# A change to a kernel

A Trainium2 kernel in Tile for eight cores. Each change is traced through the code before it is run; then its result is given, and at the end why.

## The reference

~~~python
import jax, jax.numpy as jnp
from jax import lax
import numpy as np
D_MODEL = 2048
BATCH = 1
SEQ = 256
DEPTH = 1
CHUNK = 64
N_LEFT_CHUNKS = 8
BAND = (N_LEFT_CHUNKS + 1) * CHUNK
ATT_WIDTH = D_MODEL // 2
ATT_HEADS = 8
ATT_HEAD_DIM = ATT_WIDTH // ATT_HEADS
MAX_REL = 128
REL_SIZE = 2 * MAX_REL + 1
GRN_WIDTH = D_MODEL - ATT_WIDTH
GRN_HEADS = 8
GRN_KEY_DIM = GRN_WIDTH // GRN_HEADS
GRN_VAL_DIM = GRN_WIDTH // GRN_HEADS
MIX_WIDTH = ATT_WIDTH + GRN_WIDTH
IN_COLS = 3 * ATT_WIDTH + 4 * GRN_WIDTH
D_FF = -(-8 * D_MODEL // (3 * 256)) * 256
EPS = 1e-6
kernel_name = "hybrid_chunk_attn_hgrn2_block"
def rmsnorm(x, gain):
    xf = x.astype(jnp.float32)
    y = xf * lax.rsqrt(jnp.mean(xf * xf, axis=-1, keepdims=True) + EPS)
    return (y * gain.astype(jnp.float32)).astype(x.dtype)
def chunk_band_attention(q, k, v, rel_bias):
    B, S, H, Dh = q.shape
    n_chunks = S // CHUNK
    qc = q.reshape(B, n_chunks, CHUNK, H, Dh)
    pad = ((0, 0), (N_LEFT_CHUNKS * CHUNK, 0), (0, 0), (0, 0))
    kp = jnp.pad(k, pad).reshape(B, n_chunks + N_LEFT_CHUNKS, CHUNK, H, Dh)
    vp = jnp.pad(v, pad).reshape(B, n_chunks + N_LEFT_CHUNKS, CHUNK, H, Dh)
    band_idx = jnp.arange(n_chunks)[:, None] + jnp.arange(N_LEFT_CHUNKS + 1)[None, :]
    kb = kp[:, band_idx].reshape(B, n_chunks, BAND, H, Dh)
    vb = vp[:, band_idx].reshape(B, n_chunks, BAND, H, Dh)
    scores = jnp.einsum('bcqhd,bckhd->bhcqk', qc, kb,
                        preferred_element_type=jnp.float32) * (Dh ** -0.5)
    dist = N_LEFT_CHUNKS * CHUNK + jnp.arange(CHUNK)[:, None] - jnp.arange(BAND)[None, :]
    rel_idx = jnp.clip(dist, -MAX_REL, MAX_REL) + MAX_REL
    bias = rel_bias.astype(jnp.float32)[:, rel_idx]
    scores = scores + bias[None, :, None]
    key_chunk = (jnp.arange(n_chunks)[:, None] - N_LEFT_CHUNKS
                 + jnp.arange(BAND)[None, :] // CHUNK)
    valid = key_chunk >= 0
    scores = jnp.where(valid[None, None, :, None, :], scores, jnp.finfo(jnp.float32).min)
    p = jax.nn.softmax(scores, axis=-1).astype(v.dtype)
    out = jnp.einsum('bhcqk,bckhd->bcqhd', p, vb)
    return out.reshape(B, S, H, Dh)
def hgrn2_mixer(q_raw, f_raw, i_val, g_raw, lb, gnorm_gain):
    B, S, _ = q_raw.shape
    n_chunks = S // CHUNK
    dtype = q_raw.dtype
    q = jax.nn.silu(q_raw.astype(jnp.float32))
    lbf = lb.astype(jnp.float32)
    f = lbf + (1.0 - lbf) * jax.nn.sigmoid(f_raw.astype(jnp.float32))
    k = 1.0 - f
    shp_k = (B, n_chunks, CHUNK, GRN_HEADS, GRN_KEY_DIM)
    q = q.reshape(shp_k)
    k = k.reshape(shp_k)
    b = jnp.cumsum(jnp.log(f).reshape(shp_k), axis=2)
    b_last = b[:, :, -1:]
    v = i_val.astype(jnp.float32).reshape(B, n_chunks, CHUNK, GRN_HEADS, GRN_VAL_DIM)
    q_dec = q * jnp.exp(b)
    a = jnp.einsum('bcthk,bcshk->bchts', q_dec, k * jnp.exp(-b))
    causal = jnp.tril(jnp.ones((CHUNK, CHUNK), dtype=bool))
    a = jnp.where(causal, a, 0.0)
    o_intra = jnp.einsum('bchts,bcshv->bcthv', a, v)
    u = jnp.einsum('bcshk,bcshv->bchkv', k * jnp.exp(b_last - b), v)
    decay = jnp.exp(b_last[:, :, 0])
    def step(state, inp):
        u_c, d_c = inp
        return d_c[..., None] * state + u_c, state
    s0 = jnp.zeros((B, GRN_HEADS, GRN_KEY_DIM, GRN_VAL_DIM), jnp.float32)
    _, s_start = lax.scan(step, s0, (jnp.swapaxes(u, 0, 1), jnp.swapaxes(decay, 0, 1)))
    s_start = jnp.swapaxes(s_start, 0, 1)
    o_inter = jnp.einsum('bcthk,bchkv->bcthv', q_dec, s_start)
    o = (o_intra + o_inter).reshape(B, S, GRN_HEADS, GRN_VAL_DIM)
    o = o * lax.rsqrt(jnp.mean(o * o, axis=-1, keepdims=True) + EPS) * gnorm_gain.astype(jnp.float32)
    o = o.reshape(B, S, GRN_HEADS * GRN_VAL_DIM) * jax.nn.silu(g_raw.astype(jnp.float32))
    return o.astype(dtype)
def setup_float32(seed: int = 0) -> dict:
    key = jax.random.key(0)
    ks = jax.random.split(key, 16)
    f32 = jnp.float32
    x = jax.random.normal(ks[0], (BATCH, SEQ, D_MODEL), f32)
    norm1_gain = 1.0 + 0.02 * jax.random.normal(ks[1], (DEPTH, D_MODEL), f32)
    w_in = jax.random.normal(ks[2], (DEPTH, D_MODEL, IN_COLS), f32) * D_MODEL ** -0.5
    rel_bias = 0.1 * jax.random.normal(ks[3], (DEPTH, ATT_HEADS, REL_SIZE), f32)
    lower_bounds = 0.1 * jax.random.normal(ks[4], (DEPTH + 1, GRN_WIDTH), f32)
    grn_norm_gain = 1.0 + 0.02 * jax.random.normal(ks[5], (DEPTH, GRN_VAL_DIM), f32)
    attn_out_gain = 1.0 + 0.02 * jax.random.normal(ks[6], (DEPTH, ATT_WIDTH), f32)
    w_out = jax.random.normal(ks[7], (DEPTH, MIX_WIDTH, D_MODEL), f32) * MIX_WIDTH ** -0.5
    norm2_gain = 1.0 + 0.02 * jax.random.normal(ks[8], (DEPTH, D_MODEL), f32)
    w_gate = jax.random.normal(ks[9], (DEPTH, D_MODEL, D_FF), f32) * D_MODEL ** -0.5
    w_up = jax.random.normal(ks[10], (DEPTH, D_MODEL, D_FF), f32) * D_MODEL ** -0.5
    w_down = jax.random.normal(ks[11], (DEPTH, D_FF, D_MODEL), f32) * D_FF ** -0.5
    final_gain = 1.0 + 0.02 * jax.random.normal(ks[12], (D_MODEL,), f32)
    return {"x": x, "norm1_gain": norm1_gain, "w_in": w_in, "rel_bias": rel_bias,
            "lower_bounds": lower_bounds, "grn_norm_gain": grn_norm_gain,
            "attn_out_gain": attn_out_gain, "w_out": w_out, "norm2_gain": norm2_gain,
            "w_gate": w_gate, "w_up": w_up, "w_down": w_down, "final_gain": final_gain}
def reference_float32(x, norm1_gain, w_in, rel_bias, lower_bounds, grn_norm_gain, attn_out_gain,
              w_out, norm2_gain, w_gate, w_up, w_down, final_gain):
    B, S, _ = x.shape
    lb_all = jnp.cumsum(jax.nn.softmax(lower_bounds.astype(jnp.float32), axis=0), axis=0)
    for l in range(DEPTH):
        h = rmsnorm(x, norm1_gain[l])
        proj = h @ w_in[l]
        o1 = ATT_WIDTH
        q_a = proj[..., 0:o1].reshape(B, S, ATT_HEADS, ATT_HEAD_DIM)
        k_a = proj[..., o1:2 * o1].reshape(B, S, ATT_HEADS, ATT_HEAD_DIM)
        v_a = proj[..., 2 * o1:3 * o1].reshape(B, S, ATT_HEADS, ATT_HEAD_DIM)
        base = 3 * ATT_WIDTH
        q_r = proj[..., base:base + GRN_WIDTH]
        f_r = proj[..., base + GRN_WIDTH:base + 2 * GRN_WIDTH]
        i_r = proj[..., base + 2 * GRN_WIDTH:base + 3 * GRN_WIDTH]
        g_r = proj[..., base + 3 * GRN_WIDTH:base + 4 * GRN_WIDTH]
        attn = chunk_band_attention(q_a, k_a, v_a, rel_bias[l]).reshape(B, S, ATT_WIDTH)
        attn = rmsnorm(attn, attn_out_gain[l])
        rec = hgrn2_mixer(q_r, f_r, i_r, g_r, lb_all[l], grn_norm_gain[l])
        mixed = jnp.concatenate([attn, rec.astype(attn.dtype)], axis=-1)
        x = x + (mixed @ w_out[l]).astype(x.dtype)
        h2 = rmsnorm(x, norm2_gain[l])
        ff = jax.nn.silu(h2 @ w_gate[l]) * (h2 @ w_up[l])
        x = x + (ff @ w_down[l]).astype(x.dtype)
    return rmsnorm(x, final_gain)
_drawn_inputs = setup_float32
def setup_float32(seed=0):
    import zlib
    import numpy as np
    out = dict(_drawn_inputs(seed))
    spreads = {}
    factors = {'lower_bounds': 8.0,
     'grn_norm_gain': 6.814,
     'attn_out_gain': 4.566,
     'norm2_gain': 4.718,
     'final_gain': 2.903}
    for name, (base, spread) in spreads.items():
        noise = np.random.default_rng([zlib.crc32(name.encode()), seed]).standard_normal(out[name].shape)
        drawn = base * np.exp(spread * noise) if base else spread * noise
        out[name] = __import__('jax').numpy.asarray(drawn.astype(out[name].dtype))
    for name, factor in factors.items():
        out[name] = (out[name] * factor).astype(out[name].dtype)
    return out
def setup_inputs():
    return {k: jnp.asarray(v).astype(jnp.bfloat16) for k, v in setup_float32(0).items()}
def reference(**inputs):
    out = reference_float32(**{k: v.astype(jnp.float32) for k, v in inputs.items()})
    return jax.tree.map(lambda v: v.astype(jnp.bfloat16), out)
~~~

## The kernel

This version passes the check below. Parts that the changes do not touch are left out, as marked.

~~~python
import concourse.bass as bass
from concourse import mybir
BF = mybir.dt.bfloat16
F32 = mybir.dt.float32
U8 = mybir.dt.uint8
ACT = mybir.ActivationFunctionType
ALU = mybir.AluOpType
AXX = mybir.AxisListType.X
EPS = 1e-6
G8 = [list(range(8))]
A8 = ("core_a", "core_b", "hbm")
SCALE = 128 ** -0.5
# ... lines 13 to 25 left out
def kernel(tc, ins, outs):
    nc = tc.nc
    with tc.sbuf_pool(name="sb", bufs=1) as sb:
        with tc.manual_schedule():
            _body(tc, nc, ins, outs, sb)
def _body(tc, nc, ins, outs, sb):
    with tc.psum_pool(name="ps", bufs=1) as pp:
        _stages(tc, nc, ins, outs, sb, pp)
def _stages(tc, nc, ins, outs, sb, pp):
# ... lines 35 to 40 left out
    def T(name, shape, dt=BF, tag=None):
        return sb.tile(shape, dt, name=name, **({"tag": tag} if tag else {}))
    V, A, P, PE, SP = nc.vector, nc.scalar, nc.gpsimd, nc.tensor, nc.sync
    wm = T("wm", [128, 512])
    V.memset(wm[:].bitcast(F32), 0.0)
    def warm(n, wj=None):
        wb = bank(j=wj)
        for _ in range(n):
            PE.matmul(wb[:], lhsT=wm[:, 0:128], rhs=wm[:], start=True, stop=True)
    warm(5)
    inflight = []
    def load(out, in_, depth=4, after=(), eng=SP):
        i_ = eng.dma_start(out=out, in_=in_).ins
        deps = [d for d in after]
        if depth and len(inflight) >= depth:
            deps.append(inflight[-depth])
        for d in deps:
            tc.add_manual_dep(i_, d.name, SYNC, reason="load pacing")
        inflight.append(i_)
        return i_
    x = ins["x"][0]
    xs = T("xs", [128, 2, 2048])
    xsf = xs[:].rearrange("p h c -> p (h c)")
    xv = x.rearrange("(h p) c -> p h c", p=128)
    for c in range(4):
        load(xs[:, :, c * 512:(c + 1) * 512], xv[:, :, c * 512:(c + 1) * 512], depth=0)
    pid = SP.partition_id()
    par = pid % 2
    pr = pid // 2
    wv = ins["w_in"][0].rearrange("(k p) c -> p k c", p=128)
# ... lines 71 to 75 left out
    col = [SP.snap(tbase[r] + qoff[r]) for r in range(3)]
    gcol = SP.snap(pid * 128 + 6144)
    owncol = SP.snap(pid * 256)
    def load_win(r, k0, k1, **kw):
        load(win[r][:, k0:k1, :], wv[:, k0:k1, bass.ds(col[r], 256)], **kw)
    A.preload_act_table_set("natural_log_exp_and_others")
    g1r = T("g1r", [16, 128])
    A.dma_start(out=g1r[:], in_=ins["norm1_gain"][0].rearrange("(k p) -> k p", p=128))
    apid = A.partition_id()
    acol = A.snap((4096 - (apid % 2) * 1024) + ((apid // 2 + 3) % 4) * 256)
    for c in range(4):
        load(win[0][:, 4 * c:4 * c + 4, :], wv[:, 4 * c:4 * c + 4, bass.ds(acol, 256)], depth=0, eng=A)
    identf = T("identf", [128, 128], F32)
    P.memset(identf[:], 0.0)
    P.affine_select(out=identf[:], in_=identf[:], compare_op=ALU.not_equal, fill=1.0, base=0,
                    pattern=[[-1, 128]], channel_multiplier=1)
    ident = T("ident", [128, 128])
    V.tensor_copy(ident[:], identf[:])
    rext = nc.dram_tensor("rext", [512], BF)
    rb = ins["rel_bias"][0]
    P.dma_start(out=rext[0:257].rearrange("(o c) -> o c", o=1), in_=rb[0:1, 0:257])
    P.dma_start(out=rext[257:512].rearrange("(c o) -> c o", o=1), in_=rb[0:1, 256:257].broadcast_to([255, 1]))
    lbr = T("lbr", [128, 2])
    P.dma_start(out=lbr[:], in_=ins["lower_bounds"].rearrange("r p -> p r"))
    gn = T("gn", [128, 1])
    P.dma_start(out=gn[:], in_=ins["grn_norm_gain"].rearrange("o p -> p o"))
    ag = T("ag", [128, 1])
    P.dma_start(out=ag[:], in_=ins["attn_out_gain"].rearrange("o p -> p o"))
    g2 = T("g2", [128, 2])
    P.dma_start(out=g2[:], in_=ins["norm2_gain"][0].rearrange("(b p) -> p b", p=128))
    fg = T("fg", [128, 256])
    P.dma_start(out=fg[:], in_=ins["final_gain"][:].rearrange("(o c) -> o c", o=1).broadcast_to([128, 256]))
    anti = T("anti", [128, 128])
    P.memset(anti[:], 0.0)
    P.affine_select(out=anti[:], in_=anti[:], compare_op=ALU.not_equal, fill=1.0, base=-127,
                    pattern=[[1, 128]], channel_multiplier=1)
    cmf = T("cmf", [128, 128], F32)
    P.memset(cmf[:], 1.0)
    P.affine_select(out=cmf[:], in_=cmf[:], compare_op=ALU.is_ge, fill=0.0, base=0,
                    pattern=[[1, 128]], channel_multiplier=-1)
    ones = T("ones", [128, 128])
    V.memset(ones[:], 1.0)
    ones8 = T("ones8", [8, 128], F32)
    V.memset(ones8[:], 1.0)
    epsb = T("epsb", [128, 1], F32)
    V.memset(epsb[:], EPS)
    g1p = bank(BF)
    PE.transpose(g1p[:, 0:16], g1r[:], ident[0:16, 0:16])
    g1 = T("g1", [128, 16], F32)
    V.tensor_copy(g1[:], g1p[:, 0:16])
    sndb = T("sndb", [128, 3, 8, 256])
    rcvb = T("rcvb", [128, 3072], F32)
    snd = [sndb[:, 0], sndb[:, 0], sndb[:, 1]]
    rcv2 = [rcvb[:, 1024 * r:1024 * r + 1024].bitcast(BF).rearrange("p (s t) -> p s t", s=8) for r in range(2)]
    rcv = [rcv2[0], rcv2[0], rcv2[1]]
    for r in (0, 2):
        P.memset(snd[r].rearrange("p s t -> p (s t)").bitcast(F32), 0.0)
    hk = T("hk", [128, 2, 128])
    for b in range(2):
        src = rext[1 + 128 * b:1 + 128 * b + 128]
        P.dma_start(out=hk[:, b, :], in_=bass.AP(tensor=src.tensor, offset=src.offset, ap=[[1, 128], [1, 128]]))
    def rsqrt_mean(out, in_, n, tmp):
        p = out.shape[0]
        A.activation(tmp, in_, ACT.Ln, bias=epsb[0:p, :], scale=1.0 / n)
        A.activation(out, tmp, ACT.Exp, scale=-0.5)
    vpid = V.partition_id()
    vpr = vpid // 2
    vq = [V.snap(((vpr + 3 - r) % 4) * 2) for r in range(3)]
    ppid = P.partition_id()
    pp1 = P.snap(((ppid // 2 + 2) % 4) * 2)
    vp = [V.snap(((vpr + r + 1) % 4) * 2) for r in range(3)]
    xt = T("xt", [128, 16, 256])
    xo = T("xo", [128, 2, 2, 128], F32)
    junk = xo[:, 0].rearrange("p b t -> p (b t)").bitcast(BF)
    loc = [None] + [T(f"loc{r}", [128, 2, 256]) for r in (1, 2)]
    mx = [T(f"mx{h}", [128, 2, 128]) for h in range(2)]
    mall = [T(f"mall{h}", [128, 8, 2, 128]) for h in range(2)]
    sa = [T(f"sa{h}", [1, 128], F32) for h in range(2)]
    saall = [T(f"saall{h}", [8, 128], F32) for h in range(2)]
    x2g = [T(f"x2g{h}", [128, 2, 128]) for h in range(2)]
    h2b = T("h2b", [128, 2, 8, 2, 128])
    h2 = [h2b[:, h] for h in range(2)]
    sx = [T(f"sx{h}", [1, 128], F32) for h in range(2)]
    sxall = [T(f"sxall{h}", [8, 128], F32) for h in range(2)]
    sndf = sndb[:].rearrange("p r s t -> p (r s t)")
# ... lines 161 to 171 stand in the diff
    gv = ins["w_gate"][0].rearrange("(k p) c -> p k c", p=128)
    uv = ins["w_up"][0].rearrange("(k p) c -> p k c", p=128)
    wl = xsf[:, 0:2048].rearrange("p (k c) -> p k c", k=16)
    wd = winb[:].rearrange("p r k c -> p (r k c)").rearrange("p (r b c) -> p r b c", r=8, b=6)
    dv = ins["w_down"][0].rearrange("(r q) c -> r q c", q=704)
    def load_gu(c0, c1, **kw):
# ... lines 178 to 185 stand in the diff
            kw = {"rearrange": pattern} if a2a else {"repeat": pattern}
            inc = cc.remote_dma_broadcast_einops(dst, src, remote_sem=s, **kw)
            return (s, inc, dst)
        def recv(tok):
            cc.wait_inc(tok[0], tok[1], acquire=[tok[2]])
        ss1 = T("ss1", [128, 2, 4], F32)
        pj = [None] * 3
        def proj(r, k0, k1):
            if k0 == 0:
                pj[r] = bank()
            for k in range(k0, k1):
                for b in range(2):
                    PE.matmul(pj[r][:, b * 256:(b + 1) * 256], lhsT=win[r][:, k, b * 128:(b + 1) * 128],
                              rhs=xt[:, k, :], start=(k == 0 and b == 0), stop=(k == 15), skip_group_check=True)
        for c in range(4):
            pt = bank(BF)
            ptv = pt[:].rearrange("p (k h t) -> p k h t", k=4, h=2)
            for k in range(4):
# ... lines 204 to 221 stand in the diff
        rs1 = T("rs1", [128, 2], F32)
        s1t = T("s1t", [128, 2], F32)
        rsqrt_mean(rs1[:], s1[:], 2048, s1t[:])
        mq = T("mq", [1, 128])
        V.memset(mq[:], 0.0)
        V.memset(mq[:, 0:64], 1.0)
        mk = T("mk", [1, 128])
        V.memset(mk[:], 0.0)
        V.memset(mk[:, 64:128], -1e30)
        cm = T("cm", [128, 256], U8)
        for h in range(2):
            V.tensor_copy(cm[:, 128 * h:128 * h + 128], cmf[:])
            V.memset(cm[0:64, 128 * h + 64:128 * h + 128], 0)
        cmask = T("cmask", [128, 256], F32)
        V.memset(cmask[:], 1.0)
        for c in range(4):
            V.memset(cmask[:, 64 * c:64 * c + 1], 0.0)
        at = T("at", [128, 2, 128])
        V.memset(at[:], 0.0)
        lbe = T("lbe", [128, 4], F32)
        V.tensor_tensor(lbe[:, 0:1], lbr[:, 1:2], lbr[:, 0:1], op=ALU.subtract)
        A.activation(lbe[:, 0:1], lbe[:, 0:1], ACT.Exp)
        V.tensor_scalar(lbe[:, 0:1], lbe[:, 0:1], 1.0, None, op0=ALU.add)
        V.reciprocal(lbe[:, 1:2], lbe[:, 0:1])
        V.tensor_scalar(lbe[:, 2:3], lbe[:, 1:2], -1.0, 1.0, op0=ALU.mult, op1=ALU.add)
        gnf = T("gnf", [128, 1], F32)
        V.tensor_copy(gnf[:], gn[:])
        agf = T("agf", [128, 1], F32)
        V.tensor_copy(agf[:], ag[:])
        g2f = T("g2f", [128, 2], F32)
        V.tensor_copy(g2f[:], g2[:])
        proj(1, 0, 8)
        proj(1, 8, 16)
        rbp = bank()
        for h in range(2):
            PE.matmul(rbp[:, h * 128:(h + 1) * 128], lhsT=rs1[:, h:h + 1].broadcast_to([128, 128]),
                      rhs=identf[:], start=True, stop=True)
        rbc = T("rbc", [128, 256], F32)
        A.copy(rbc[:], rbp[:, 0:256])
        rbq = T("rbq", [128, 256], F32)
        P.tensor_scalar(rbq[:], rbc[:], SCALE, None, op0=ALU.mult)
        e1 = evac(1)
# ... lines 264 to 272 stand in the diff
        recv(a0)
        fq, qr = [sndf[:, 4096 + 1024 * i:5120 + 1024 * i].bitcast(F32).rearrange("p (s t) -> p s t", s=2) for i in range(2)]
        rb2 = rbc[:].unsqueeze(1).broadcast_to([128, 2, 256])
        V.tensor_tensor(qr, rcv[0][:, bass.ds(vp[0], 2), :], rb2, op=ALU.mult)
        V.tensor_scalar(fq, qr, -40.0, None, op0=ALU.max)
# ... lines 278 to 283 stand in the diff
        A.activation(fs, fs, ACT.Ln, bias=1.0)
        A.activation(fs, fs, ACT.Exp, scale=-1.0)
        V.tensor_scalar(ft, fs, lbe[:, 2:3], lbe[:, 1:2], op0=ALU.mult, op1=ALU.add)
        A.activation(qs, fq[:, 1, :], ACT.Exp, scale=-1.0)
        A.activation(lf, ft, ACT.Ln)
        A.activation(qs, qs, ACT.Ln, bias=1.0)
        A.activation(qs, qs, ACT.Exp, scale=-1.0)
# ... lines 291 to 297 stand in the diff
        turn[1] = 6
        for h in range(2):
            sc = bank()
            for kb in range(h + 1):
                o = sc[:, kb * 128:(kb + 1) * 128]
                PE.matmul(o, lhsT=qa[:, h * 128:(h + 1) * 128], rhs=ka[:, kb * 128:(kb + 1) * 128],
                          start=True, stop=False)
                PE.matmul(o, lhsT=hk[:, h - kb, :], rhs=anti[:], start=False, stop=(kb != h))
                if kb == h:
                    PE.matmul(o, lhsT=mq[:], rhs=mk[:], start=False, stop=True)
            nm = T(f"nm{h}", [128, 1], F32)
            V.tensor_reduce(nm[:], sc[:, 0:128 * (h + 1)], axis=AXX, op=ALU.max, negate=True)
            scs.append(sc)
            nms.append(nm)
        gp = bank()
        for k in range(16):
            PE.matmul(gp[:, 0:256], lhsT=wg_own[:, k, :], rhs=xt[:, k, :], start=(k == 0), stop=(k == 15))
        pxo = bank(BF, 0)
        for h in range(2):
            for b in range(2):
                PE.transpose(pxo[:, (2 * h + b) * 128:(2 * h + b + 1) * 128],
                             xown_s[:, h, b * 128:(b + 1) * 128], ident[:])
        pe_, rsum, rinv, pbs, pts = [], [], [], [], []
        for h in range(2):
            nk = 128 * (h + 1)
            pe_.append(T(f"pe{h}", [128, nk], F32))
            rsum.append(T(f"rsum{h}", [128, 1], F32))
            rinv.append(T(f"rinv{h}", [128, 1], F32))
            pbs.append(T(f"pb{h}", [128, nk]))
            pts.append(T(f"pt{h}", [128, nk]))
        def softexp(h):
            A.activation(pe_[h][:], scs[h][:, 0:128 * (h + 1)], ACT.Exp, bias=nms[h][:], accum_out=rsum[h][:])
        def softnorm(h):
            V.reciprocal(rinv[h][:], rsum[h][:])
            V.tensor_scalar(pbs[h][:], pe_[h][:], rinv[h][:], None, op0=ALU.mult)
        def soft_t(h):
            ptp = bank(BF)
            for kb in range(h + 1):
                PE.transpose(ptp[:, kb * 128:(kb + 1) * 128], pbs[h][:, kb * 128:(kb + 1) * 128], ident[:])
            A.copy(pts[h][:], ptp[:, 0:128 * (h + 1)])
        bt = T("bt", [128, 256], F32)
        V.tensor_tensor_scan(bt[:], cmask[:], lf, 0.0, op0=ALU.mult, op1=ALU.add)
        gr = T("gr", [128, 256], F32)
        gc = T("gc", [128, 256], F32)
        gsg = T("gsg", [128, 256], F32)
        sg = T("sg", [128, 256], F32)
        softexp(0)
        softnorm(0)
        eb = T("eb", [128, 256], F32)
        A.activation(enb, bt[:], ACT.Exp, scale=-1.0)
        A.activation(eb[:], bt[:], ACT.Exp)
        kd = T("kd", [128, 256])
        V.tensor_tensor(kd[:], kt, enb, op=ALU.mult)
        V.tensor_tensor(gr[:], gp[:, 0:256], rbc[:], op=ALU.mult)
        P.tensor_scalar(gc[:], gr[:], -40.0, None, op0=ALU.max)
        kl = T("kl", [128, 256])
        ebl = eb[:].rearrange("p (c t) -> p c t", c=4)[:, :, 63:64]
        V.tensor_tensor(kl[:].rearrange("p (c t) -> p c t", c=4), kd[:].rearrange("p (c t) -> p c t", c=4),
                        ebl.broadcast_to([128, 4, 64]), op=ALU.mult)
        qd = T("qd", [128, 256])
        V.tensor_tensor(qd[:], qf, eb[:], op=ALU.mult)
        softexp(1)
        recv(a2)
        vtp = bank(BF)
        for i in range(2):
            for h in range(2):
                PE.transpose(vtp[:, (2 * i + h) * 128:(2 * i + h + 1) * 128],
                             rcv[2][:, bass.ds(pp2 + i, 1), h * 128:(h + 1) * 128].rearrange("p o t -> p (o t)"), ident[:])
        vt = T("vt", [128, 2, 2, 128])
        vtv = vtp[:, 0:512].rearrange("p (a b c) -> p a b c", a=2, b=2)
        for h in range(2):
            A.activation(vt[:, :, h, :], vtv[:, :, h, :], ACT.Copy, scale=rs1[:, h:h + 1])
        vi, va = vt[:, 0], vt[:, 1]
        soft_t(0)
        klp = bank(BF)
        for h in range(2):
            PE.transpose(klp[:, h * 128:(h + 1) * 128], kl[:, h * 128:(h + 1) * 128], ident[:])
        klt = T("klt", [128, 2, 128])
        V.tensor_copy(klt[:].rearrange("p h k -> p (h k)"), klp[:, 0:256])
        aps = bank()
        for h in range(2):
            PE.matmul(aps[:, h * 128:(h + 1) * 128], lhsT=kd[:, h * 128:(h + 1) * 128], rhs=qd[:, h * 128:(h + 1) * 128],
                      start=True, stop=True)
        V.copy_predicated(at[:].rearrange("p h t -> p (h t)"), cm[:], aps[:, 0:256])
        up = [bank() for _ in range(2)]
        ub = lambda c: up[c % 2][:, (c // 2) * 128:(c // 2) * 128 + 128]
        for c in range(3):
            lo = 64 * (c % 2)
            PE.matmul(ub(c), lhsT=klt[lo:lo + 64, c // 2, :], rhs=vi[lo:lo + 64, c // 2, :],
                      start=True, stop=True)
        stb = [T(f"stb{c}", [128, 128]) for c in range(3)]
        stf0 = T("stf0", [128, 128], F32)
        stf1 = T("stf1", [128, 128], F32)
        sts = [None] + stb
        sqa = [T(f"sqa{h}", [128, 128]) for h in range(2)]
        sqo = [T(f"sqo{h}", [128, 128]) for h in range(2)]
        osg = [T(f"osg{h}", [128, 128], F32) for h in range(2)]
        rso = [T(f"rso{h}", [128, 128], F32) for h in range(2)]
        rst = [T(f"rst{h}", [128, 128], F32) for h in range(2)]
        V.tensor_copy(stb[0][:], ub(0))
        A.activation(gsg[:], gc[:], ACT.Exp, scale=-1.0)
        A.activation(gsg[:], gsg[:], ACT.Ln, bias=1.0)
        A.activation(gsg[:], gsg[:], ACT.Exp, scale=-1.0)
        for h in range(2):
            hs = slice(128 * h, 128 * h + 128)
            P.tensor_tensor(sg[:, hs], gr[:, hs], gsg[:, hs], op=ALU.mult)
        softnorm(1)
        V.tensor_copy(stf0[:], ub(0))
        V.scalar_tensor_tensor(stf1[:], in0=stf0[:], scalar=eb[:, 127:128], in1=ub(1), op0=ALU.mult, op1=ALU.add)
        oa, og = [], []
        def out_rec(h):
            o = bank()
            PE.matmul(o[:, 0:128], lhsT=vi[:, h, :], rhs=at[:, h, :], start=True, stop=False)
            if h == 0:
                PE.matmul(o[:, 64:128], lhsT=sts[1][:], rhs=qd[:, 64:128], start=False, stop=True)
            else:
# ... lines 414 to 419 stand in the diff
            return sso
        def out_att(h):
            o = bank()
            for kb in range(h + 1):
                PE.matmul(o[:, 0:128], lhsT=va[:, kb, :], rhs=pts[h][:, kb * 128:(kb + 1) * 128],
                          start=(kb == 0), stop=(kb == h))
            oa.append(o)
            A.activation(sqa[h][:], o[:, 0:128], ACT.Square)
            V.tensor_scalar(mx[h][:, 0, :], o[:, 0:128], agf[:], None, op0=ALU.mult)
        def att_sq(h):
            o = bank()
            PE.matmul(o[0:1, 0:128], lhsT=ones[:, 0:1], rhs=sqa[h][:], start=True, stop=True)
            V.tensor_copy(sa[h][:], o[0:1, 0:128])
        a_sa, a_mx = [], []
        def finish_mix(h, sso):
            rsqrt_mean(rso[h][:], sso[:, 0:128], 128, rst[h][:])
            V.tensor_tensor(osg[h][:], og[h][:, 0:128], sg[:, h * 128:(h + 1) * 128], op=ALU.mult)
            att_sq(h)
            a_sa.append(send(saall[h][:], sa[h][:], "R p f -> S (R p) f"))
            m = V.scalar_tensor_tensor(mx[h][:, 1, :], in0=osg[h][:], scalar=gnf[:], in1=rso[h][:],
                                       op0=ALU.mult, op1=ALU.mult)
            a_mx.append(send(mall[h][:].rearrange("p r a t -> p r (a t)"), mx[h][:].rearrange("p a t -> p (a t)")))
            return m
        out_att(0)
        sso0 = out_rec(0)
# ... lines 445 to 453 stand in the diff
        gu = [(c, s_) for c in range(8) for s_ in (0, 1)]
        def load_gu2(n, **kw):
            for _ in range(n):
                c, s_ = gu.pop(0)
# ... lines 458 to 465 stand in the diff
            ssx = bank(j=j)
            for b in range(2):
                PE.matmul(ssx[0:1, 0:128], lhsT=ones[:, 0:1], rhs=sqx[h][:, b, :], start=(b == 0), stop=(b == 1))
            V.tensor_copy(sx[h][:], ssx[0:1, 0:128])
            a_sx.append(send(sxall[h][:], sx[h][:], "R p f -> S (R p) f"))
        for h in range(2):
            jb = 5 * h
            recv(a_sa[h])
            rp = bank(j=jb)
            PE.matmul(rp[:, 0:128], lhsT=ones8[:], rhs=saall[h][:], start=True, stop=True)
            ra = T(f"ra{h}", [128, 128], F32)
            rat = T(f"rat{h}", [128, 128], F32)
            rag = T(f"rag{h}", [128, 2, 128], F32, tag="rag")
            rsqrt_mean(ra[:], rp[:, 0:128], 1024, rat[:])
            for b in range(2):
                A.activation(rag[:, b, :], ra[:], ACT.Copy, scale=g2f[:, b:b + 1])
            recv(a_mx[h])
            yv = [bank(j=jb + 1 + s_)[:, 0:256].rearrange("p (b t) -> p b t", b=2) for s_ in range(2)]
            for s_ in (1, 0):
                for b in range(2):
                    for r in range(8):
                        PE.matmul(yv[s_][:, b, :], lhsT=wo[:, 8 * s_ + r, b * 128:(b + 1) * 128],
                                  rhs=mall[h][:, r, s_, :], start=(r == 0), stop=(r == 7))
                if s_ == 1:
                    if h == 1:
                        sum_x2(0, 3)
                    rr = T(f"rr{h}", [128, 2, 128], F32, tag="rr")
                    V.tensor_tensor(rr[:], yv[1], xo[:, h], op=ALU.add)
                    rrg = T(f"rrg{h}", [128, 2, 128], F32, tag="rrg")
                    V.tensor_tensor(rrg[:], rr[:], g2f[:].unsqueeze(2).broadcast_to([128, 2, 128]), op=ALU.mult)
            tag_ = T(f"tag{h}", [128, 2, 128], F32, tag="tag")
            V.tensor_tensor(tag_[:], yv[0], rag[:], op=ALU.mult)
            xg = V.tensor_tensor(x2g[h][:], tag_[:], rrg[:], op=ALU.add)
            a_h2.append(send(h2[h].rearrange("p r a t -> p r (a t)"), x2g[h][:].rearrange("p a t -> p (a t)")))
            ta = T(f"ta{h}", [128, 2, 128], F32, tag="ta")
# ... lines 501 to 516 stand in the diff
        r2s = [T(f"r2{h}", [128, 128], F32) for h in range(2)]
        r2t = T("r2t", [128, 128], F32)
        def rstd2(h):
            recv(a_sx[h])
# ... lines 521 to 617 stand in the diff
~~~

## The check

Each version is built for the chip and then run in the instruction-level simulator with its race detector on. The run must end, and the outputs must be finite and agree with the reference within bounds. A version can fail by a data race, a semaphore race, a deadlock, NaN or inf, wrong values, a read of memory that it has not written, or a refusal by the build. The simulator fills memory that was never written with NaN and refuses most reads of bytes that still belong to an earlier tile. Tile gives a tile its slot at its first write; tiles of one tag take their slots in the order in which the code first writes them, while other ready work may be reordered; a deadlock over slots is found when the kernel is built.

## Change 1, to the kernel above

~~~diff
--- before.py
+++ after.py
@@ -161,11 +161,12 @@
     ff = [sndf[:, 768 * h:768 * h + 768].rearrange("p (n t) -> p n t", n=6) for h in range(2)]
     gsb, slb, usb = [sndf[:, 1536 * i:1536 * i + 1536].bitcast(F32).rearrange("p (n t) -> p n t", n=6)
                      for i in (1, 2, 3)]
-    fall = [T(f"fall{h}", [128, 8, 5, 128]) for h in range(2)]
+    falla = [T(f"falla{h}", [128, 8, 3, 128]) for h in range(2)]
+    fallb = [T(f"fallb{h}", [128, 8, 2, 128]) for h in range(2)]
     fall5 = [mall[0][0:64, 4 * h:4 * h + 4].rearrange("p r s t -> p (r s t)").rearrange("p (r t) -> p r t", r=8)
              for h in range(2)]
-    fin = [T(f"fin{h}", [128, 129], F32) for h in range(2)]
-    finall = [rcvb[:, 1032 * h:1032 * h + 1032].rearrange("p (r c) -> p r c", r=8) for h in range(2)]
+    fin = [T(f"fin{h}", [128, 258]) for h in range(2)]
+    finall = [rcvb[:, 1032 * h:1032 * h + 1032].bitcast(BF).rearrange("p (r c) -> p r c", r=8) for h in range(2)]
     wo = T("wo", [128, 16, 256])
     wov = ins["w_out"][0].rearrange("(k p) c -> p k c", p=128)
     wgu = T("wgu", [128, 16, 2, 704])
@@ -178,8 +179,8 @@
         for c in range(c0, c1):
             load(wgu[:, 2 * c:2 * c + 2, 0, :], gv[:, 2 * c:2 * c + 2, :], **kw)
             load(wgu[:, 2 * c:2 * c + 2, 1, :], uv[:, 2 * c:2 * c + 2, :])
-    shared = [t[:] for t in [rcvb] + mall + saall + [h2b] + sxall + fall]
-    with tc.collective(replica_groups=G8, shared_outs=shared, sems=17) as cc:
+    shared = [t[:] for t in [rcvb] + mall + saall + [h2b] + sxall + falla + fallb]
+    with tc.collective(replica_groups=G8, shared_outs=shared, sems=18) as cc:
         sems = list(cc.sems)
         def send(dst, src, pattern="R p f -> S p R f", a2a=False):
             s = sems.pop(0)
@@ -204,18 +205,22 @@
                 for h in range(2):
                     cc_ = (4 * c + k) * 128
                     PE.transpose(ptv[:, k, h, :], xs[:, h, cc_:cc_ + 128], ident[:])
-            V.tensor_tensor(xt[:, 4 * c:4 * c + 3, :], pt[:, 0:768].rearrange("p (k t) -> p k t", k=3),
-                            g1[:, 4 * c:4 * c + 3].unsqueeze(2).broadcast_to([128, 3, 256]), op=ALU.mult)
-            A.activation(xt[:, 4 * c + 3, :], pt[:, 768:1024], ACT.Copy, scale=g1[:, 4 * c + 3:4 * c + 4])
+            V.tensor_tensor(xt[:, 4 * c:4 * c + 2, :], pt[:, 0:512].rearrange("p (k t) -> p k t", k=2),
+                            g1[:, 4 * c:4 * c + 2].unsqueeze(2).broadcast_to([128, 2, 256]), op=ALU.mult)
+            for k in (2, 3):
+                A.activation(xt[:, 4 * c + k, :], pt[:, 256 * k:256 * k + 256], ACT.Copy,
+                             scale=g1[:, 4 * c + k:4 * c + k + 1])
+        for c in range(4):
             for h in range(2):
                 A.activation(junk, xs[:, h, c * 512:(c + 1) * 512], ACT.Square, accum_out=ss1[:, h, c:c + 1])
         proj(0, 0, 16)
         def evac(r):
             src = pj[r][:].rearrange("p (b t) -> p b t", b=2)
             return V.tensor_copy(snd[r][:, bass.ds(vq[r], 2), :], src)
-        for r in (1, 2):
-            for c in range(4):
-                load_win(r, 4 * c, 4 * c + 4)
+        for c in range(4):
+            load_win(1, 4 * c, 4 * c + 4)
+        for c in range(2):
+            load_win(2, 4 * c, 4 * c + 4)
         evac(0)
         s1 = T("s1", [128, 2], F32)
         V.tensor_reduce(s1[:], ss1[:], axis=AXX, op=ALU.add)
@@ -264,9 +269,10 @@
         a0 = send(rcv[0], snd[0], "R p S f -> S p R f", a2a=True)
         load_wg = lambda c, **kw: load(wg_own[:, 4 * c:4 * c + 4, :], wv[:, 4 * c:4 * c + 4, bass.ds(gcol, 128)], **kw)
         xown_s = T("xown_s", [128, 2, 256])
-        for c in range(4):
-            load_wg(c, after=[e1.ins] if c == 0 else [])
-        load(xown_s[:], xv[:, :, bass.ds(owncol, 256)])
+        for c in range(2, 4):
+            load_win(2, 4 * c, 4 * c + 4, after=[e1.ins] if c == 2 else [])
+        for c in range(2):
+            load_wg(c)
         proj(2, 0, 16)
         f32t = lambda i: xsf[:, 512 * i:512 * i + 512].bitcast(F32)
         fs, ft, kt, lf, qs, enb, qf = [f32t(i) for i in range(7)]
@@ -278,6 +284,9 @@
         e2 = evac(2)
         for i, b_ in enumerate((rbq, rbc)):
             P.tensor_tensor(loc[1][:, i, :], rcv[1][:, bass.ds(pp1 + i, 1), :].rearrange("p o t -> p (o t)"), b_[:], op=ALU.mult)
+        for c in range(2, 4):
+            load_wg(c, after=[e2.ins] if c == 2 else [])
+        load(xown_s[:], xv[:, :, bass.ds(owncol, 256)])
         a2 = send(rcv[2], snd[2], "R p S f -> S p R f", a2a=True)
         qa, ka = loc[1][:, 0, :], loc[1][:, 1, :]
         A.activation(fs, fq[:, 0, :], ACT.Exp, scale=-1.0)
@@ -291,7 +300,7 @@
         P.tensor_scalar(kt, ft, -1.0, 1.0, op0=ALU.mult, op1=ALU.add)
         P.tensor_tensor(qf, qr[:, 1, :], qs, op=ALU.mult)
         for c in (2, 3, 0, 1):
-            load(wo[:, 4 * c:4 * c + 4, :], wov[:, 4 * c:4 * c + 4, :], after=[e2.ins] if c == 2 else [])
+            load(wo[:, 4 * c:4 * c + 4, :], wov[:, 4 * c:4 * c + 4, :])
         load_gu(0, 1)
         pp2 = PE.snap(((PE.partition_id() // 2 + 3) % 4) * 2)
         scs, nms = [], []
@@ -414,6 +423,8 @@
                 PE.matmul(o[:, 0:64], lhsT=sts[2][:], rhs=qd[:, 128:192], start=False, stop=False)
                 PE.matmul(o[:, 64:128], lhsT=sts[3][:], rhs=qd[:, 192:256], start=False, stop=True)
             og.append(o)
+            if h == 0:
+                warm(2, wj=1)
             A.activation(sqo[h][:], o[:, 0:128], ACT.Square)
             sso = bank()
             PE.matmul(sso[:, 0:128], lhsT=ones[:], rhs=sqo[h][:], start=True, stop=True)
@@ -445,9 +456,9 @@
         m0 = finish_mix(0, sso0)
         V.scalar_tensor_tensor(stb[2][:], in0=stf1[:], scalar=eb[:, 191:192], in1=ub(2), op0=ALU.mult, op1=ALU.add)
         V.tensor_copy(stb[1][:], stf1[:])
+        warm(4, wj=1)
         soft_t(1)
         A.copy(xo[:].rearrange("p a b t -> p (a b t)"), pxo[:, 0:512])
-        warm(3, wj=1)
         sso1 = out_rec(1)
         out_att(1)
         m1 = finish_mix(1, sso1)
@@ -458,8 +469,8 @@
                 load(wgu[:, 2 * c:2 * c + 2, s_, :], (gv, uv)[s_][:, 2 * c:2 * c + 2, :], **kw)
                 kw.pop("after", None)
         gu.pop(0), gu.pop(0)
-        load_gu2(2, after=[m0.ins])
-        load_gu2(2, after=[m1.ins])
+        load_gu2(1, after=[m0.ins])
+        load_gu2(1, after=[m1.ins])
         x2b, a_h2, a_sx, rrs = [], [], [], []
         sqx = [T(f"sqx{h}", [128, 2, 128]) for h in range(2)]
         def sum_x2(h, j):
@@ -501,16 +512,13 @@
             V.tensor_tensor(ta[:], yv[0], ra[:].unsqueeze(1).broadcast_to([128, 2, 128]), op=ALU.mult)
             x2 = T(f"x2{h}", [128, 2, 128])
             V.tensor_tensor(x2[:], ta[:], rr[:], op=ALU.add)
-            load_gu2(1 if h == 0 else 9, after=[xg.ins])
+            load_gu2(1 if h == 0 else len(gu), after=[xg.ins])
             A.activation(sqx[h][:], x2[:], ACT.Square)
             x2b.append(x2)
             if h == 0:
                 warm(5, wj=3)
             else:
                 warm(2, wj=4)
-        for c in range(8):
-            V.tensor_copy(wl[:, 2 * c:2 * c + 2, :].rearrange("p k (s f) -> p k s f", s=2),
-                          wgu[:, 2 * c:2 * c + 2, :, 640:704])
         for r in range(8):
             load(wd[:, r, 0:5, :], dv[r, 0:640, :].rearrange("(b p) c -> p b c", p=128))
         load(wd[0:64, :, 5, :], dv[:, 640:704, :].rearrange("r p c -> p r c"))
@@ -521,97 +529,114 @@
             rp = bank()
             PE.matmul(rp[:, 0:128], lhsT=ones8[:], rhs=sxall[h][:], start=True, stop=True)
             rsqrt_mean(r2s[h][:], rp[:, 0:128], 2048, r2t[:])
-        def glu(h, gp_, up_, np_, f0, n):
-            rb_ = r2s[h][0:np_, :].unsqueeze(1).broadcast_to([np_, n, 128])
-            gs, sl, us = [t_[0:np_, f0:f0 + n, :] for t_ in (gsb, slb, usb)]
-            V.tensor_tensor(gs, gp_.rearrange("p (n t) -> p n t", n=n), rb_, op=ALU.mult)
+        def glu_parts(h, j):
+            c, n0, n1 = 128 * h, 0, 128
+            if j == 5:
+                gp_, up_, n1 = bk[5][0:64, c:c + 128], bk[5][64:128, c:c + 128], 64
+            else:
+                gp_, up_ = bk[j][:, c:c + 128], bk[j][:, 256 + c:384 + c]
+            return (gp_, up_, r2s[h][0:n1, :]) + tuple(t_[0:n1, j, :] for t_ in (gsb, slb, usb))
+        def glu_in(h, j):
+            gp_, up_, rb_, gs, sl, us = glu_parts(h, j)
+            V.tensor_tensor(gs, gp_, rb_, op=ALU.mult)
             A.activation(sl, gs, ACT.Silu)
-            V.tensor_tensor(us, up_.rearrange("p (n t) -> p n t", n=n), rb_, op=ALU.mult)
-            V.tensor_tensor(ff[h][0:np_, f0:f0 + n, :], us, sl, op=ALU.mult)
+            V.tensor_tensor(us, up_, rb_, op=ALU.mult)
+        def glu_out(h, j):
+            gp_, up_, rb_, gs, sl, us = glu_parts(h, j)
+            V.tensor_tensor(ff[h][0:64 if j == 5 else 128, j, :], us, sl, op=ALU.mult)
+            if j == 2:
+                a_fa.append(send(falla[h][:].rearrange("p r a t -> p r (a t)"), ff[h][:, 0:3, :].rearrange("p a t -> p (a t)")))
+            if j == 4:
+                a_fb.append(send(fallb[h][:].rearrange("p r a t -> p r (a t)"), ff[h][:, 3:5, :].rearrange("p a t -> p (a t)")))
+            if j == 5:
+                a_f5.append(send(fall5[h], ff[h][0:64, 5, :]))
         def wcol(i, k):
             if i == 10:
                 return wl[:, k, :]
             return wgu[:, k, i % 2, 128 * (i // 2):128 * (i // 2) + 128]
-        a_ff, a_f5 = [], []
-        def send_ff(h):
-            a_ff.append(send(fall[h][:].rearrange("p r a t -> p r (a t)"), ff[h][:, 0:5, :].rearrange("p a t -> p (a t)")))
-        def send_f5(h):
-            a_f5.append(send(fall5[h], ff[h][0:64, 5, :]))
+        a_fa, a_fb, a_f5 = [], [], []
         turn[1] = 2
         bk = [bank(j=j) for j in range(5)]
-        order = (10, 8, 9, 0, 1, 2, 3, 4, 5, 6, 7)
-        KB = 6
         def up_mm(i, k, h):
             c = (i % 2) * 256 + 128 * h
             PE.matmul(bk[i // 2][:, c:c + 128], lhsT=wcol(i, k), rhs=h2b[:, h, k // 2, k % 2, :],
                       start=(k == 0 and i % 2 == 0 and h == 0), stop=(k == 15), skip_group_check=True)
-        for h in range(2):
-            recv(a_h2[h])
-            for k in range(KB):
-                for i in range(10):
-                    up_mm(i, k, h)
-                if h == 0 and k == 1:
-                    sum_x2(1, 5)
+        KB, KE = 8, 14
+        for k0 in range(0, KB, 4):
+            for h in range(2):
+                if k0 == 0:
+                    recv(a_h2[h])
+                for k in range(k0, k0 + 4):
+                    for i in range(10):
+                        up_mm(i, k, h)
+                    if h == 0 and k == 1:
+                        sum_x2(1, 5)
         bk.append(bank(j=5))
+        for c in range(8):
+            V.tensor_copy(wl[:, 2 * c:2 * c + 2, :].rearrange("p k (s f) -> p k s f", s=2),
+                          wgu[:, 2 * c:2 * c + 2, :, 640:704])
         for h in range(2):
             rstd2(h)
         A.preload_act_table_set("silu_and_others")
-        for k in range(KB, 16):
-            if k == 12:
-                for kk in range(KB):
-                    for h in range(2):
-                        up_mm(10, kk, h)
-            for i in order:
-                if i == 10 and k < 12:
-                    continue
+        for k in range(KB, KE):
+            for i in range(10):
                 up_mm(i, k, 0)
-            if k == 12:
-                for kk in range(KB, 12):
-                    up_mm(10, kk, 0)
-        def blk(i, h, p0=0, p1=128):
-            c = (i % 2) * 256 + 128 * h
-            return bk[i // 2][p0:p1, c:c + 128]
-        def glu_blk(h, j):
-            if j == 5:
-                glu(h, blk(10, h, 0, 64), blk(10, h, 64, 128), 64, 5, 1)
-                send_f5(h)
-            else:
-                glu(h, blk(2 * j, h), blk(2 * j + 1, h), 128, j, 1)
-        for j in (5, 4, 0, 1, 2, 3):
-            glu_blk(0, j)
-        send_ff(0)
-        for j in (5, 4, 0, 1, 2, 3):
+        for j in range(6):
             for i in ((10,) if j == 5 else (2 * j, 2 * j + 1)):
-                for k in range(KB, 16):
+                for k in range(0 if j == 5 else KE, 16):
+                    up_mm(i, k, 0)
+            glu_in(0, j)
+            if j > 0:
+                glu_out(0, j - 1)
+        glu_out(0, 5)
+        for j in range(6):
+            for i in ((10,) if j == 5 else (2 * j, 2 * j + 1)):
+                for k in range(0 if j == 5 else KB, 16):
                     up_mm(i, k, 1)
-            glu_blk(1, j)
+            glu_in(1, j)
+            glu_out(1, j)
         A.preload_act_table_set("natural_log_exp_and_others")
-        send_ff(1)
         for h in range(2):
             yd = bank()
             o = yd[:, 0:256]
             for b in range(2):
                 PE.matmul(yd[:, b * 128:(b + 1) * 128], lhsT=x2b[h][:, b, :], rhs=ident[:], start=(b == 0), stop=False,
                           skip_group_check=True)
+            def down(r, b):
+                if b == 5:
+                    l, w_ = fall5[h][:, r, :], wd[0:64, r, 5, :]
+                else:
+                    l, w_ = (falla[h][:, r, b, :] if b < 3 else fallb[h][:, r, b - 3, :]), wd[:, r, b, :]
+                PE.matmul(o, lhsT=l, rhs=w_, start=False, stop=(r == 7 and b == 5), skip_group_check=True)
+            recv(a_fa[h])
+            if h == 0:
+                recv(a_fb[h])
+                for r in range(8):
+                    for b in range(5):
+                        down(r, b)
+            else:
+                for r in range(8):
+                    for b in range(3):
+                        down(r, b)
+                recv(a_fb[h])
+                for r in range(8):
+                    for b in range(3, 5):
+                        down(r, b)
             recv(a_f5[h])
             for r in range(8):
-                PE.matmul(o, lhsT=fall5[h][:, r, :], rhs=wd[0:64, r, 5, :], start=False, stop=False,
-                          skip_group_check=True)
-            recv(a_ff[h])
-            for r in range(8):
-                for b in range(5):
-                    PE.matmul(o, lhsT=fall[h][:, r, b, :], rhs=wd[:, r, b, :], start=False, stop=(r == 7 and b == 4),
-                              skip_group_check=True)
+                down(r, 5)
             jk = T(f"jk{h}", [128, 256], F32, tag="jk")
-            A.activation(jk[:], o, ACT.Square, accum_out=fin[h][:, 128:129])
-            V.tensor_tensor(fin[h][:, 0:128].bitcast(BF), o, fg[:], op=ALU.mult)
+            A.activation(jk[:], o, ACT.Square, accum_out=fin[h][:, 256:258].bitcast(F32))
+            V.tensor_tensor(fin[h][:, 0:256], o, fg[:], op=ALU.mult)
             a_fin = send(finall[h], fin[h][:])
             recv(a_fin)
             sf = T(f"sf{h}", [128, 1], F32)
-            V.tensor_reduce(sf[:], finall[h][:, :, 128:129].rearrange("p r o -> p (r o)"), axis=AXX, op=ALU.add)
+            V.tensor_reduce(sf[:], finall[h][:, :, 256:258].bitcast(F32).rearrange("p r o -> p (r o)"), axis=AXX, op=ALU.add)
             rf = T(f"rf{h}", [128, 1], F32)
             rft = T(f"rft{h}", [128, 1], F32)
             rsqrt_mean(rf[:], sf[:], 2048, rft[:])
             yo_ = xs[:, h, :].rearrange("p (r c) -> p r c", r=8)
-            V.tensor_scalar(yo_, finall[h][:, :, 0:128].bitcast(BF), rf[:], None, op0=ALU.mult)
-            SP.dma_start(out=outs[0][0, h * 128:(h + 1) * 128, :], in_=xs[:, h, :])
+            V.tensor_scalar(yo_[:, 0:5, :], finall[h][:, 0:5, 0:256], rf[:], None, op0=ALU.mult)
+            A.activation(yo_[:, 5:8, :], finall[h][:, 5:8, 0:256], ACT.Copy, scale=rf[:])
+            SP.dma_start(out=outs[0][0, h * 128:(h + 1) * 128, 0:1280], in_=xs[:, h, 0:1280])
+            A.dma_start(out=outs[0][0, h * 128:(h + 1) * 128, 1280:2048], in_=xs[:, h, 1280:2048])
~~~

### Trace

1. Hunks, in order.
 - `fall` [8,5,128] becomes `falla` [8,3,128] and `fallb` [8,2,128]. `fin` becomes [128,258] bf16 and `finall` a bf16 view of `rcvb`.
 - `shared` lists the new tiles; `sems` goes from 17 to 18.
 - The xt scaling is split 2/2 between vector and scalar, and the Squares move after that loop.
 - The loads of `win[2]`, `wg_own`, `xown_s` and `wo` get new places and pacing edges.
 - `warm(2, wj=1)` enters `out_rec(0)`. `warm(3, wj=1)` becomes `warm(4, wj=1)`, placed earlier.
 - `load_gu2` counts change, and the `wl` copies move down.
 - GLU is split into `glu_in`/`glu_out`; KB=8, KE=14; the up-projection order is new.
 - The down projection waits for three receipts per half.
 - The output scaling and store are split between engines.

2. Space. `fall` took 8·5·128·2 = 10240 B per half; 6144 + 4096 is the same. `fin` took 129·4 = 516 B; 258·2 is the same. `finall` spans 1032 fp32 columns = 2064 bf16 = 8·258, so both halves end at fp32 column 2064 of 3072. No growth.

3. Semaphores. The sends are a0, a2, and two each of sa, mx, sx, h2, fa, fb, f5 and fin: 2 + 16 = 18. The old code made 2 + 14 = 16 with 17 requested, so one was spare. Now `sems.pop(0)` runs 18 times on a request of 18. Does `cc.sems` hold one fewer than requested? No printed line says so; taken at face value the eighteenth pop succeeds. Each send has its own semaphore, so no wait can be met by another send's increment.

4. xt. For c=0, vector writes k=0,1 from `pt[:, 0:512]` and scalar writes k=2,3 from columns 512:768 and 768:1024. For c=3 the indices are 12,13 and 14,15. All 16 are covered, and `g1[:, 4c+k]` is a [128,1] fp32 scale. The Squares still precede the `s1` reduce. They read `xs` before any `f32t` write, and `junk` precedes the `xo` copy in program order.

5. Loads. `win[2]` chunks 0,1 come early; 2,3 come after e1 and still before `proj(2, 0, 16)`. `wg_own` chunks 0,1 follow, chunks 2,3 wait on e2, then `xown_s`, all before `gp` and `pxo`. Could the e2 edge close a cycle? e2 needs `proj(2)`, which needs loads issued earlier on SP; e1 needs `win[1]`, issued earlier still. No cycle. `wo` lost its own e2 edge, but it comes later on the queue whose `load_wg(2)` already waits for e2, and Tile tracks the data hazards. The allocation of `win` and `wg_own` is in lines left out.

6. Bank 1 for the new warm matmuls. The body of `bank` is left out. After `turn[1] = 6` the code pins `pxo` on bank 0 and warms on bank 1 while plain `bank()` calls continue. Could a live tile own bank 1? The passing code already took j=1 before `out_rec(1)`. The number and order of plain `bank()` calls is unchanged. Any holder from before `turn[1] = 6` has its reader (`rbc`, e2, `snd` evacuations) earlier in program order. Among printed tiles live at `out_rec(0)`, none is pinned to 1. The tile rows are written start=True, stop=True and never read.

7. gu loads. 16 entries minus two popped = 14. Calls take 1, 1, 1, then `len(gu)` = 11, evaluated once as an argument. Total 14, so every `wgu` chunk is loaded.

8. Up-projection, bank j<5. For k0=0, h=0, k=0, even i has start=True, which clears the bank's bits; odd i and then h=1 at k=0 overwrite clear columns. The Trainium skill's PSUM page gives exactly this: first_mm on the bank's first matmul, later groups in disjoint columns. h=0 gets k 0..7, 8..13, then 14,15; h=1 gets 0..7, then 8..15. Each k occurs once. `sum_x2(1,5)` runs once, at k0=0, h=0, k=1, before `bk.append(bank(j=5))`. Bank 5 gets i=10, k 0..15 for h=0 with start at k=0, then h=1 without start.

9. `wl`. The copies now follow the first matmul loops, but every `up_mm(10, ...)` is later still, so the bytes are written first. They wait for all of `wgu`; no earlier send sits behind them on the vector queue, since `sx[1]` was copied in `sum_x2(1,5)`. No cross-core wait closes a ring.

10. GLU. For j=5, `glu_parts` gives gate partitions 0..63, up partitions 64..127, n1=64, matching the `wl` layout (gate 64, up 64). `gsb`, `slb`, `usb` are shared by both halves. `glu_in(1,0)` comes after `glu_out(0,5)`, so overwrites follow reads in program order and Tile orders them. PE writes of h=1 into bank j against vector reads of h=0: same tile, serialised by Tile's bank tracking. `a_fa` goes at j=2 with ff 0..2 written, `a_fb` at j=4 with 3,4, `a_f5` at j=5 with 64 partitions.

11. Remote reuse. `fall5` lies on `mall[0]`. A sender of f5 has received h2[0] from every core, and each core sends that only after its yv matmuls read `mall[0]`. `finall` on `rcvb` is later still. `falla` and `fallb` have no other user.

12. Down projection. All of b 0..4 for r 0..7, then b=5; stop lands on r=7, b=5, the last issued in both branches. `recv(a_fa)`, `recv(a_fb)` and `recv(a_f5)` precede their reads.

13. `fin`. The accumulator goes to bytes 512..515, 4-byte aligned; the row stride 258 bf16 is 129 fp32, so the strided bitcast divides evenly. One doubt: the low half of an fp32 sum, seen as bf16, can have an all-ones exponent, and the send carries it as bf16. That copy is a move without arithmetic; arithmetic reads columns 256:258 only as fp32, and `yo_` reads 0:256. Whether the simulator tests a moved value for finiteness is not shown.

14. Output. Vector fills r 0..4 (1280 columns) and scalar fills 5..7; the two stores cover 0:1280 and 1280:2048. `xs` h=0 covers `wl`, whose last reader is `up_mm(10, 15, 1)`, earlier in program order. Copy with a [128,1] scale is already used.

15. Weighing. No printed line yields a race, a missing wait or a wrong index. The riskiest new access is the fp32 sum sent through a bf16 view, closed by `finall[h][:, :, 256:258].bitcast(F32)` reading it back whole. A finiteness test on that transfer, or a semaphore held back from the 18, remains the residual doubt. The forecast is a pass.

Verdict before the run: it passes the check (chance of passing: 68 in 100).

### Result

The version produced NaN or inf.

~~~text
concourse.bass_interp.WorkerFailure: Worker process crashed during simulation: 2 (exit code 1), 5 (exit code 1)
Worker 2 raised bass_rust.NonfiniteError: fin0_199 has 1 nan elements, 0.0030281007751937986%
(The other workers' errors are in this exception's `raised`, and on stderr.)
~~~

## Trying a fix

Step 13 found it: `fin0_199` is `fin[0]`, and one NaN at 0.0030281 per cent is one element of 128·258 = 33024 bf16 elements, half an fp32 sum. The repair here moves whole fp32 words, whose upper halves stay finite. Worker 5's own message is not printed.

~~~diff
--- before.py
+++ after.py
@@ -166,6 +166,6 @@
     fall5 = [mall[0][0:64, 4 * h:4 * h + 4].rearrange("p r s t -> p (r s t)").rearrange("p (r t) -> p r t", r=8)
              for h in range(2)]
-    fin = [T(f"fin{h}", [128, 258]) for h in range(2)]
-    finall = [rcvb[:, 1032 * h:1032 * h + 1032].bitcast(BF).rearrange("p (r c) -> p r c", r=8) for h in range(2)]
+    fin = [T(f"fin{h}", [128, 129], F32) for h in range(2)]
+    finall = [rcvb[:, 1032 * h:1032 * h + 1032].rearrange("p (r c) -> p r c", r=8) for h in range(2)]
     wo = T("wo", [128, 16, 256])
     wov = ins["w_out"][0].rearrange("(k p) c -> p k c", p=128)
@@ -627,16 +627,16 @@
                 down(r, 5)
             jk = T(f"jk{h}", [128, 256], F32, tag="jk")
-            A.activation(jk[:], o, ACT.Square, accum_out=fin[h][:, 256:258].bitcast(F32))
-            V.tensor_tensor(fin[h][:, 0:256], o, fg[:], op=ALU.mult)
+            A.activation(jk[:], o, ACT.Square, accum_out=fin[h][:, 128:129])
+            V.tensor_tensor(fin[h][:, 0:128].bitcast(BF), o, fg[:], op=ALU.mult)
             a_fin = send(finall[h], fin[h][:])
             recv(a_fin)
             sf = T(f"sf{h}", [128, 1], F32)
-            V.tensor_reduce(sf[:], finall[h][:, :, 256:258].bitcast(F32).rearrange("p r o -> p (r o)"), axis=AXX, op=ALU.add)
+            V.tensor_reduce(sf[:], finall[h][:, :, 128:129].rearrange("p r o -> p (r o)"), axis=AXX, op=ALU.add)
             rf = T(f"rf{h}", [128, 1], F32)
             rft = T(f"rft{h}", [128, 1], F32)
             rsqrt_mean(rf[:], sf[:], 2048, rft[:])
             yo_ = xs[:, h, :].rearrange("p (r c) -> p r c", r=8)
-            V.tensor_scalar(yo_[:, 0:5, :], finall[h][:, 0:5, 0:256], rf[:], None, op0=ALU.mult)
-            A.activation(yo_[:, 5:8, :], finall[h][:, 5:8, 0:256], ACT.Copy, scale=rf[:])
+            V.tensor_scalar(yo_[:, 0:5, :], finall[h][:, 0:5, 0:128].bitcast(BF), rf[:], None, op0=ALU.mult)
+            A.activation(yo_[:, 5:8, :], finall[h][:, 5:8, 0:128].bitcast(BF), ACT.Copy, scale=rf[:])
             SP.dma_start(out=outs[0][0, h * 128:(h + 1) * 128, 0:1280], in_=xs[:, h, 0:1280])
             A.dma_start(out=outs[0][0, h * 128:(h + 1) * 128, 1280:2048], in_=xs[:, h, 1280:2048])
~~~

An fp32 word made of two finite bf16 values takes its exponent from the upper value, so the payload is finite in either part, and the sum travels as itself. The byte count stays 516 per row, and the bitcast forms stood in the passing kernel; only their row slices 0:5 and 5:8 are new. The residual risk is a race or wrong values after this send, hidden until now in the split output path or the down projection. Chance of passing: 88 in 100.

The patched version passed the check.

The run confirms that a whole-fp32 payload gets through and that no later fault was hidden; the patched version was not run on a chip. It does not separate the tile's dtype from the send's. The patch quiets the check: the same 516 bytes per row still move. It gives up only the bf16 declarations of `fin` and `finall`, and keeps the split output scaling and stores, which no run tested alone.

## Why change 1 failed

The rule is that a value is tested for NaN in the dtype in which an access reads it. It follows from the message together with code that passes: `gsb` and `slb` are fp32 views of the bf16 tile `sndb`, read as fp32 without complaint, while `send(finall[h], fin[h][:])` read every column as bf16. Before the change the send carried fp32 words: the finite sum, and pairs of outputs whose exponent came from a finite bf16 in the high half.

Only the checker objects: on a chip the transfer, bf16 at both ends, would move the bytes without a cast, and the sum is read back through `.bitcast(F32)`.

The trace in hindsight. Step 13 noted the all-ones exponent, then left it because whether a moved value is tested "is not shown". Step 15 even called that access closed by the `.bitcast(F32)` on the reading side, which does nothing for the send. Two printed things pointed to the failure. The check lists NaN or inf as a failure of its own, beside wrong values, and the replaced code held `fin` as [128,129] fp32, bitcasting to BF only for the packed outputs. The rate was also never counted: 128 low halves per half and core, 2048 in all, each NaN or inf at about 1 in 256, so over eight cores a hit was nearly sure.

Step 3 counts rightly: a0, a2 and eight pairs make 18, and the old code's seven pairs plus two made 16.

To carry over. When a change packs an fp32 value into a bf16 tile, check the dtype in which each later access, a send included, reads it: read as bf16, the low half of an fp32 word is NaN or inf about once in 256, and this simulator refuses a NaN there.
